# A change to a kernel

A Trainium2 kernel in Tile. Each change is traced through the code before it is run; then its result is given, and at the end why.

## The inputs

From the reference program:

~~~python
D_MODEL = 1024
BATCH = 1
SEQ = 2048
DEPTH = 2
DEC_BATCH = 8
DEC_SEQ = 1
PAST_LEN = 16384
PAGE_SIZE = 128
D_MIX = D_MODEL
BRANCH_W = D_MIX // 4
RET_HEADS = 4
RET_HEAD_DIM = BRANCH_W // RET_HEADS
HGRN_HEADS = 4
HGRN_HEAD_DIM = BRANCH_W // HGRN_HEADS
S5_CH_PER_GROUP = 16
S5_GROUPS = BRANCH_W // S5_CH_PER_GROUP
S5_STATE = 64
M2_HEAD_DIM = 64
M2_HEADS = BRANCH_W // M2_HEAD_DIM
M2_GROUPS = 2
M2_STATE = 64
M2_CONV = 4
M2_CONV_CH = BRANCH_W + 2 * M2_GROUPS * M2_STATE
CHUNK = 64
ROPE_BASE = 10000.0
EPS = 1e-6
EXP_CLIP = 60.0
PROJ_SIZES = (BRANCH_W, BRANCH_W, BRANCH_W, BRANCH_W,
              BRANCH_W, BRANCH_W, BRANCH_W, BRANCH_W,
              BRANCH_W, BRANCH_W,
              BRANCH_W, M2_CONV_CH, M2_HEADS)
PROJ_TOTAL = sum(PROJ_SIZES)
kernel_name = "hybrid_ret_hgrn2_s5_ssd_step"
_first_inputs = setup_inputs
_narrow_inputs = setup_inputs
~~~

The reference program's inputs, by name, type and shape:

~~~text
x_prompt: float32 [1, 2048, 1024]
x_sample: float32 [8, 1, 1024]
state_ret: float32 [2, 8, 4, 64, 64]
state_hgrn: float32 [2, 8, 4, 64, 64]
state_s5_re: float32 [2, 8, 16, 64]
state_s5_im: float32 [2, 8, 16, 64]
state_m2_ssm: float32 [2, 8, 4, 64, 64]
state_m2_conv: float32 [2, 8, 3, 512]
norm_w: float32 [2, 1024]
w_in: float32 [2, 1024, 3332]
ret_norm_w: float32 [2, 256]
hgrn_lb_logits: float32 [2, 256]
hgrn_norm_w: float32 [2, 256]
s5_A_re: float32 [2, 16, 64]
s5_A_im: float32 [2, 16, 64]
s5_log_dt: float32 [2, 16]
s5_B_re: float32 [2, 16, 64, 16]
s5_B_im: float32 [2, 16, 64, 16]
s5_C_re: float32 [2, 16, 16, 64]
s5_C_im: float32 [2, 16, 16, 64]
s5_D: float32 [2, 256]
s5_glu_w: float32 [2, 256, 256]
s5_glu_b: float32 [2, 256]
m2_conv_w: float32 [2, 4, 512]
m2_conv_b: float32 [2, 512]
m2_dt_bias: float32 [2, 4]
m2_A_log: float32 [2, 4]
m2_D: float32 [2, 4]
m2_norm_w: float32 [2, 256]
w_out: float32 [2, 1024, 1024]
final_norm_w: float32 [1024]
~~~

## The kernel

This version passes the check below. Parts that the changes do not touch are left out, as marked.

~~~python
import copy
import math
from contextlib import ExitStack
import numpy as np
import concourse.bass as bass
import concourse.tile as tile
from concourse import mybir
from concourse._compat import with_exitstack
F32 = mybir.dt.float32
F32R = mybir.dt.float32r
BF16 = mybir.dt.bfloat16
I32 = mybir.dt.int32
AF = mybir.ActivationFunctionType
ALU = mybir.AluOpType
AX = mybir.AxisListType
PSUM = bass.MemoryType.PSUM
DRAM = bass.MemoryType.DRAM
P = 128
D = 1024
KT = 8
TB = 512
WPRI = 100
SPRI = -100
DPRI = -50
MPRI = 0
NPRI = 50
SB = 1
SH = 0
DB = 0
DH = 0
GS = 'rpdmwf'
KS_LAST = (0, 2, 1, 3)
EPRI = 100
FPRI = 300
XPRI = 0
UV = ()
DW = 4
NWR = 6
NWH = 5
NXN = 2
NBIG = 10
NHALF = 10
NMIX = 8
NGP = 4
NMP = 4
NHN = 8
NACT = 2
EPS = 1e-6
E60 = math.exp(60.0)
PAST_LEN = 16384
ROPE_BASE = 10000.0
C_RQ, C_RV, C_GQ, C_GI, C_SU, C_SG, C_MZ, C_XBC, C_DT = 0, 512, 1024, 1536, 2048, 2304, 2560, 2816, 3328
PROJ = 3332
M_ID, M_TRI, M_STR, M_ONE, M_BLK, M_GS, M_S4, M_SB, M_GD, M_SEL, M_K8, M_R4, M_GM, M_D7, M_W = (
    0, 128, 256, 384, 512, 514, 516, 548, 580, 581, 709, 773, 901, 1413, 1429)
def rotary_tables(pos):
    half = 32
    inv = (1.0 / (np.float32(ROPE_BASE) ** (np.arange(half, dtype=np.float32) / np.float32(half)))).astype(np.float32)
    ang = (pos.astype(np.float32)[:, None] * inv[None, :]).astype(np.float32).astype(np.float64)
    return np.cos(ang), np.sin(ang)
def shape_constants(seq):
    h = np.arange(4, dtype=np.float64)
    log_gamma = np.log1p(-(2.0 ** (-5.0 - h)))
    t = np.arange(seq)
    cos, sin = rotary_tables(t)
    up = np.exp(log_gamma[None, :] * ((t % P) + 1)[:, None])
    dn = np.exp(log_gamma[None, :] * (P - 1 - t % P)[:, None]) * (64.0 ** -0.5)
    g = np.concatenate([up, dn], axis=1)
    rot = np.concatenate([g[:, :, None] * cos[:, None, :], g[:, :, None] * sin[:, None, :]], axis=1)
    rot = rot.reshape(seq, 512).astype(np.float32)
    cd, sd = rotary_tables(np.full((8,), PAST_LEN))
    gd = np.concatenate([np.ones(4), np.full(4, 64.0 ** -0.5)])
    rotd = np.concatenate([gd[None, :, None] * cd[:, None, :], gd[None, :, None] * sd[:, None, :]], axis=1)
    rotd = rotd.reshape(8, 512).astype(np.float32)
    m = np.zeros((P, M_W), np.float32)
    i = np.arange(P)
    m[:, M_ID : M_ID + P] = np.eye(P)
    m[:, M_TRI : M_TRI + P] = i[:, None] <= i[None, :]
    m[:, M_STR : M_STR + P] = i[:, None] > i[None, :]
    m[:, M_ONE : M_ONE + P] = 1.0
    m[:, M_BLK] = i < 64
    m[:, M_BLK + 1] = i >= 64
    for hd in range(4):
        m[:, M_GM + hd * P : M_GM + (hd + 1) * P] = np.exp(-log_gamma[hd] * P) * (i[:, None] <= i[None, :])
    for pr in range(2):
        m[:, M_GS + pr] = np.exp(log_gamma[2 * pr + i // 64] * P)
    m[:, M_D7 : M_D7 + 16] = (i[:, None] // 16 == 7) & (i[:, None] % 16 == np.arange(16)[None, :])
    m[:, M_S4 : M_S4 + 32] = (i // 4)[:, None] == np.arange(32)[None, :]
    m[:, M_SB : M_SB + 32] = (i // 4)[:, None] == (np.arange(32) // 4)[None, :]
    m[:, M_GD] = np.exp(log_gamma[(i // 4) % 4])
    m[:, M_K8 : M_K8 + 64] = 8.0 * (np.arange(64) + 1)[None, :]
# ... lines 92 to 101 stand in the diff
    nc = tc.nc
    V, G, S, T = nc.vector, nc.gpsimd, nc.scalar, nc.tensor
    E = lambda k: G if k in GS else V
    DEPTH = A["w_in"].shape[0]
    SEQ = A["x_prompt"].shape[1]
    NB = SEQ // TB
    x_in = A["x_prompt"][0]
    dbg = A.get("dbg")
    def pool(name, bufs, **kw):
        return ctx.enter_context(tc.tile_pool(name=name, bufs=bufs, **kw))
    cp = pool("const", 1)
    lp = pool("layer", 1)
    hnp = pool("hn", NHN)
    wrp = pool("wraw", NWR)
    whp = pool("whl", NWH)
    xnp = pool("xn", NXN)
    mxp = pool("mix", NMIX)
    bigp = pool("big", NBIG)
    halfp = pool("half", NHALF)
    u8p = pool("u8", 1)
    smp = pool("small", 2)
    gps = pool("gps", NGP, space=PSUM)
    mps = pool("mps", NMP, space=PSUM)
    drp = pool("dram", 1, space=DRAM)
    uid = [0]
    alt = [""]
    AB, AH = {"s": SB, "d": DB}, {"s": SH, "d": DH}
    def nm(s):
        uid[0] += 1
        return f"{s}_{uid[0]}"
    def big(shape=(P, 1024), dt=F32):
        if alt[0] and AB[alt[0]]:
            return smp.tile(list(shape), dt, name=nm("big"), tag="big" + alt[0], bufs=AB[alt[0]])
        return bigp.tile(list(shape), dt, name=nm("big"), tag="big")
    def half(shape=(P, 512), dt=F32):
        if alt[0] and AH[alt[0]]:
            return smp.tile(list(shape), dt, name=nm("half"), tag="half" + alt[0], bufs=AH[alt[0]])
        return halfp.tile(list(shape), dt, name=nm("half"), tag="half")
    def small(shape, tag, dt=F32, bufs=None):
        bufs = bufs or (1 if tag.startswith("d_") else 2)
        return smp.tile(list(shape), dt, name=nm(tag), tag=tag, bufs=bufs)
    class Scratch:
        def __init__(self, dt=F32):
            self.t, self.o = half(), 0
        def __call__(self, shape):
            n = int(np.prod(shape[1:]))
            v = self.t[: shape[0], self.o : self.o + n]
            self.o += n
            assert self.o <= 512
            if len(shape) > 2:
                names = " ".join(f"a{i}" for i in range(len(shape) - 1))
                v = v.rearrange(f"p ({names}) -> p {names}", **{f"a{i}": k for i, k in enumerate(shape[1:])})
            return v
    def junk():
        return smp.tile([P, 512], BF16, name=nm("junk"), tag="junk", bufs=1)
    def mbank():
        return mps.tile([P, 512], F32, name=nm("mb"), tag="mb")
    def ctile(shape, name, dt=F32):
        return cp.tile(list(shape), dt, name=name, tag=name)
    def ltile(shape, name, dt=F32, bufs=1):
        return lp.tile(list(shape), dt, name=nm(name), tag=name, bufs=bufs)
    mats = ctile([P, M_W], "mats")
    x_first = [big() for _ in range(4)]
    nw_rows = half([P, P])[0:8]
    with tc.high_priority(offset=2000):
        nc.sync.dma_start(x_first[0], x_in[0:P, :])
        nc.sync.dma_start(mats[:, 0:P], A["c_mats"][:, 0:P])
        nc.sync.dma_start(nw_rows, A["norm_w"][0].rearrange("(a p) -> a p", p=P))
        nc.sync.dma_start(x_first[1], x_in[P : 2 * P, :])
    with tc.high_priority(offset=XPRI):
# ... lines 172 to 178 stand in the diff
    strict = mats[:, M_STR : M_STR + P]
    ones = mats[:, M_ONE : M_ONE + P]
    blk2 = mats[:, M_BLK : M_BLK + 2]
    gM = mats[:, M_GM : M_GM + 512].rearrange("p (a r t) -> p a r t", a=2, r=2)
    hAs = [ctile([P, 2, P], f"hAb{i}") for i in range(2)]
    zbH, zbM = ctile([P, 2, TB], "zbH"), ctile([P, 2, TB], "zbM")
    hHs = [ctile([P, 2, P], f"hHb{i}") for i in range(2)]
    for z in [zbH, zbM] + hHs + hAs:
# ... lines 187 to 192 stand in the diff
            yield r, slice(64 * r, 64 * r + 64)
    def rsqrt(out, ss, n, inv):
        p = ss.shape[0]
        ms, xh, t = [small([P, 8], f"rs{i}")[:p, :n] for i in range(3)]
        V.tensor_scalar(ms, ss, inv, EPS, ALU.mult, ALU.add)
        V.tensor_scalar(xh, ss, -0.5 * inv, -0.5 * EPS, ALU.mult, ALU.add)
        V.tensor_scalar(out.bitcast(I32), ms.bitcast(I32), -0.5, 1597463007.0, ALU.mult, ALU.add)
        for _ in range(3):
            V.tensor_tensor(t, out, out, ALU.mult)
            V.tensor_tensor(t, t, xh, ALU.mult)
            V.scalar_tensor_tensor(out, t, 1.5, out, ALU.add, ALU.mult)
    x_mid = [drp.tile([SEQ, D], F32, name=f"xmid{i}", tag=f"xmid{i}") for i in range(DEPTH)]
    s5c = [[drp.tile([P, 1024], F32, name=f"s5c{i}_{j}", tag=f"s5c{i}_{j}") for j in range(7)] for i in range(DEPTH)]
    def s5_load(l, j):
        t = big()
        nc.sync.dma_start(t, s5c[l][j])
        return t
    hA = hH = hM = None
    carry = None
    convc = None
    class Layer:
        pass
    def load_layer(L):
        l = L.l
        rows = half([P, P])[0:56]
        A_ = A
        nc.sync.dma_start(rows[0:8], A_["norm_w"][l].rearrange("(a p) -> a p", p=P))
        nc.sync.dma_start(rows[8:10], A_["ret_norm_w"][l].rearrange("(a p) -> a p", p=P))
        nc.sync.dma_start(rows[10:12], A_["hgrn_norm_w"][l].rearrange("(a p) -> a p", p=P))
        nc.sync.dma_start(rows[12:14], A_["m2_norm_w"][l].rearrange("(a p) -> a p", p=P))
        nc.sync.dma_start(rows[14:18], A_["m2_conv_b"][l].rearrange("(a p) -> a p", p=P))
        nc.sync.dma_start(rows[18:34], A_["m2_conv_w"][l].rearrange("k (a p) -> (k a) p", p=P))
        nc.sync.dma_start(rows[34:36], A_["s5_glu_b"][l].rearrange("(a p) -> a p", p=P))
        nc.sync.dma_start(rows[36 : 36 + 2 * DEPTH], A_["hgrn_lb_logits"].rearrange("l (a p) -> (l a) p", p=P))
        nc.sync.dma_start(rows[40:48], A_["s5_A_re"][l].rearrange("(q r) p -> q (r p)", r=2))
        nc.sync.dma_start(rows[48:56], A_["s5_A_im"][l].rearrange("(q r) p -> q (r p)", r=2))
        if DEPTH == 1:
            nc.sync.dma_start(rows[38:40], A_["hgrn_lb_logits"].rearrange("l (a p) -> (l a) p", p=P))
        yield 4
        ps = mbank()
        T.transpose(ps[:, :56], rows, mats[:56, M_ID : M_ID + 56])
        vt = ltile([P, 56], "vt", bufs=2)
        V.tensor_copy(vt, ps[:, :56])
        L.vt = vt
        L.norm = vt[:, 0:8]
        L.ret_w, L.hgrn_w, L.m2_w = vt[:, 8:10], vt[:, 10:12], vt[:, 12:14]
        L.conv_b, L.conv_w, L.glu_b = vt[:, 14:18], vt[:, 18:34], vt[:, 34:36]
        L.are, L.aim = vt[:, 40:48], vt[:, 48:56]
        lbt = ltile([P, 4], "lbt", bufs=2)
        lb_calc(vt[:, 36 : 36 + 2 * DEPTH].rearrange("p (l a) -> p l a", a=2), l, lbt[:, 0:2], lbt[:, 2:4], P, 2)
        L.lb, L.olb = lbt[:, 0:2], lbt[:, 2:4]
        m2 = ltile([P, 12], "m2c", bufs=2)
        nc.sync.dma_start(m2[:, 0:4], A["m2_dt_bias"][l].partition_broadcast(P))
        nc.sync.dma_start(m2[:, 4:8], A["m2_A_log"][l].partition_broadcast(P))
        nc.sync.dma_start(m2[:, 8:12], A["m2_D"][l].partition_broadcast(P))
        S.activation(m2[:, 4:8], m2[:, 4:8], AF.Exp)
        V.tensor_scalar(m2[:, 4:8], m2[:, 4:8], -1.0, None, ALU.mult)
        L.dtb, L.mA, L.mD = m2[:, 0:4], m2[:, 4:8], m2[:, 8:12]
        L.ready = True
    def load_gw(L):
        gw = half([P, 2, 256])
        nc.sync.dma_start(gw, A["s5_glu_w"][L.l].rearrange("(k p) n -> p k n", p=P))
        return gw
    def cmul(outr, outi, ar, ai, br, bi, shape, neg_i=False):
        wide = int(np.prod(shape[1:])) >= 256
        e = E('w') if wide else V
        t2 = tmp_c(shape)
        V.tensor_tensor(outr, ar, br, ALU.mult)
        e.tensor_tensor(t2, ai, bi, ALU.mult)
        V.tensor_tensor(outr, outr, t2, ALU.subtract)
        t3, t4 = outi, tmp_c(shape)
        V.tensor_tensor(t3, ar, bi, ALU.mult)
        e.tensor_tensor(t4, ai, br, ALU.mult)
        if neg_i:
            names = " ".join(f"a{i}" for i in range(len(shape) - 1))
            fl = lambda t: t.rearrange(f"p {names} -> p ({names})") if len(shape) > 2 else t
            V.scalar_tensor_tensor(fl(outi), fl(t3), -1.0, fl(t4), ALU.mult, ALU.subtract)
        else:
            V.tensor_tensor(outi, t3, t4, ALU.add)
    def tmp_c(shape):
# ... lines 273 to 287 left out
    def exp_poly(out, x, n, scr):
        xc, k, acc = [scr([P, n]) for _ in range(3)]
        ki = scr([P, n]).bitcast(I32)
# ... lines 291 to 301 left out
    def sincos(sn, cn, hi, lo, shape, keep=True):
        n = tmp_c(shape)
        r = tmp_c(shape) if keep else hi
        V.tensor_tensor(n, hi, lo, ALU.add)
# ... lines 306 to 313 left out
        V.tensor_tensor(r, r, lo, ALU.add)
# ... lines 315 to 323 left out
    def s5_setup(L):
# ... lines 325 to 330 left out
        lv = ldt.rearrange("p (q r) -> p q r", r=2)
        ldq = sc([P, 8])
        V.tensor_copy(ldq[0:64], lv[0:64, :, 0])
        V.tensor_copy(ldq[64:128], lv[64:128, :, 1])
# ... lines 335 to 410 left out
        for ri, name in ((0, "s5_C_re"), (1, "s5_C_im")):
            for hf in range(2):
# ... lines 413 to 418 left out
                T.transpose(ps[:, :P], cin.rearrange("p a b -> p (a b)"), ident)
# ... lines 420 to 427 left out
        ps = mbank()
# ... lines 429 to 432 left out
        for hf in range(2):
# ... lines 434 to 437 left out
            G.memset(ctz, 0.0)
            G.memset(gtile[:, 1], 0.0)
# ... lines 440 to 444 left out
            q4 = slice(4 * hf, 4 * hf + 4)
# ... lines 446 to 450 left out
            for ri in range(2):
                bt = half()
                ps = mbank()
                for q in range(4):
                    T.transpose(ps[:, q * P : (q + 1) * P], ep[:, ri, q].rearrange("p m c -> p (m c)"), ident)
                S.copy(bt, ps)
# ... lines 457 to 485 left out
        for tt in range(4):
# ... lines 487 to 492 left out
    def norm_first(hn):
        ps = mbank()
# ... lines 495 to 498 left out
        for tt, xt in enumerate(x_first):
# ... lines 500 to 502 left out
            rss.append(rs)
        for tt, xt in enumerate(x_first):
            tsl = slice(tt * P, (tt + 1) * P)
            rs = rss[tt]
            V.tensor_scalar(xt, xt, rs, None, ALU.mult)
            for k4 in range(2):
                ps = mbank()
                for i in range(4):
                    kt = 4 * k4 + i
                    T.transpose(ps[:, i * P : (i + 1) * P], xt[:, kt * P : (kt + 1) * P], ident)
# ... lines 513 to 518 left out
    def norm_block(L, rows, rs, hn):
# ... lines 520 to 528 left out
        for k2 in range(KT // 2):
# ... lines 530 to 534 left out
            for j in range(2):
                kt = 2 * k2 + j
                ps = mbank()
                for tt in range(4):
                    T.transpose(ps[:, tt * P : (tt + 1) * P], xt[:, tt, j * P : (j + 1) * P], ident)
# ... lines 540 to 542 left out
                hn.append(h)
# ... lines 544 to 546 left out
    def gemm(lhs, w, c0, mode, evac, dec=None, tail=None, ks=(0, 1, 2, 3), late=False):
        n = 256 + (4 if tail is not None else 0)
        per = 2 if (mode == "T" and tail is None) else 1
# ... lines 550 to 553 left out
        def load(ki):
            k2 = ks[ki]
            with tc.high_priority(offset=WPRI):
# ... lines 557 to 562 left out
                S.copy(hl[:, 0, :, :n], raw[:, :, :n])
                V.tensor_tensor(hl[:, 1, :, :n], raw[:, :, :n], hl[:, 0, :, :n].bitcast(F32), ALU.subtract)
            hls.append(hl)
            raws.append(raw)
# ... lines 567 to 619 left out
    def gemm_wide(lhs, w, c0, evac, dec=None, ks=tuple(range(KT)), pre=None, lead=2):
# ... lines 621 to 623 left out
        def load(kt):
            with tc.high_priority(offset=WPRI):
# ... lines 626 to 628 left out
                S.copy(hl[:, 0, 0:512], raw[:, 0:512])
                V.tensor_tensor(hl[:, 1, 0:512], raw[:, 0:512], hl[:, 0, 0:512].bitcast(F32), ALU.subtract)
            raws.append(raw)
            hls.append(hl)
# ... lines 633 to 651 left out
        for tt in range(4):
# ... lines 653 to 665 left out
    def mix_store(B, kt0, srcs, wcol):
        for k2 in range(2):
            yield B.free(kt0 + k2)
            ps = mbank()
            for tt in range(4):
                T.transpose(ps[:, tt * P : (tt + 1) * P], srcs(tt)[:, k2 * P : (k2 + 1) * P], ident)
# ... lines 672 to 675 left out
    def head_post(ob, gate, og):
        sq = half([P, 4, 2, 64])
        S.activation(sq, ob, AF.Square)
# ... lines 679 to 682 left out
        V.tensor_tensor(og, ob, gate, ALU.mult)
# ... lines 684 to 713 left out
    def collect(total, f):
        st = {}
        def g(n, bank):
            if not st:
                st["t"], st["o"] = half()[0:8], 0
            t = st["t"][:, st["o"] : st["o"] + n]
            S.copy(t, bank[0:8, :n])
            for j in range(1, 4):
                V.tensor_tensor(t, t, bank[32 * j : 32 * j + 8, :n], ALU.add)
            st["o"] += n
            if st["o"] == total:
                f(st["t"][:, :total])
        return g
    class Dec:
        def __init__(self, L, src):
            self.L, self.l, self.src = L, L.l, src
            self.d = {n: dram([8, c], f"pd_{n}") for n, c in
                      (("q", 256), ("k", 256), ("rv", 256), ("rg", 256), ("gq", 256), ("gf", 256), ("gi", 256), ("gg", 256),
                       ("su", 256), ("sg", 256), ("mz", 256), ("xm", 256), ("xD", 256), ("dt", 4), ("dA", 4), ("o0", 256), ("o1", 256), ("o2", 256), ("o3", 256))}
# ... lines 733 to 754 left out
        def chunk(self, name):
            def two(a, b):
# ... lines 757 to 760 left out
            def rq(t):
                t1, t2, rotd = half()[0:8], half()[0:8], half()[0:8]
# ... lines 763 to 766 left out
                V.tensor_tensor(v4(t2), v4(t), tb[:, 1, :, None, :].to_broadcast([8, 8, 2, 32]), ALU.mult)
                V.tensor_tensor(v4(t)[:, :, 0, :], v4(t1)[:, :, 0, :], v4(t2)[:, :, 1, :], ALU.subtract)
                V.tensor_tensor(v4(t)[:, :, 1, :], v4(t1)[:, :, 1, :], v4(t2)[:, :, 0, :], ALU.add)
                two("q", "k")(t)
            def su(t):
                self.put("su", t)
# ... lines 773 to 812 left out
            f = {"rq": rq, "rv": two("rv", "rg"), "gf": two("gf", "gq"), "gi": two("gi", "gg"), "su": su, "sg": sg, "xbc": xbc, "mz": mz}[name]
            return lambda: self.hn, collect({"su": 256, "sg": 256, "mz": 260}.get(name, 512), f)
# ... lines 815 to 818 left out
        def update(self, state, out, decay, k, v32, q, extra=None):
            st, kv = big([P, 16, 64]), big([P, 16, 64])
            nc.sync.dma_start(st, state.rearrange("b h (x k) v -> (b h x) k v", k=16))
# ... lines 822 to 828 left out
            E('c').tensor_tensor(kv, k[:, :, None].to_broadcast(sh), v[:, 0:64][:, None, :].to_broadcast(sh), ALU.mult)
            if decay is None:
                decay = v[:, 64:65]
            if decay.shape[1] == 1:
                V.scalar_tensor_tensor(st, st, decay, kv, ALU.mult, ALU.add)
            else:
                V.tensor_tensor(st, st, decay[:, :, None].to_broadcast(sh), ALU.mult)
                V.tensor_tensor(st, st, kv, ALU.add)
            nc.sync.dma_start(out.rearrange("b h (x k) v -> (b h x) k v", k=16), st)
            E('c').tensor_tensor(kv, st, q[:, :, None].to_broadcast(sh), ALU.mult)
# ... lines 839 to 868 left out
        def mix_H(self):
# ... lines 870 to 880 left out
            q, fr, v = self.load("gq", "d_q", 128), self.load("gf", "d_f", 128), self.load("gi", "d_v32", 32)
# ... lines 882 to 917 left out
        def mix_S(self):
# ... lines 919 to 930 left out
            uv = self.d["su"].rearrange("b (q r c) -> r b q c", r=2, c=16)
# ... lines 932 to 951 left out
            for r in range(2):
                sl = slice(64 * r, 64 * r + 64)
# ... lines 954 to 960 left out
            for i in range(2):
                T.transpose(ps[0:64, i * P : (i + 1) * P], xn[:, i].rearrange("p b q -> p (b q)"), ident)
# ... lines 963 to 968 left out
            nc.sync.dma_start(ud[:, 0], self.d["su"])
# ... lines 970 to 1006 left out
        def out(self, hf, last):
            def f(t):
                cs = slice(hf * 512, hf * 512 + 512)
# ... lines 1010 to 1013 left out
                if last and hf == 1:
# ... lines 1015 to 1020 left out
                    for i in range(2):
                        fw = half()[0:8]
                        c2 = slice(i * 512, i * 512 + 512)
# ... lines 1024 to 1027 left out
    def gemm_A(L, B):
        w = A["w_in"][L.l]
        dec = B.dec and B.dec.chunk("rq")
        def rotate(ps, rt):
            t1, t2 = half(), half()
# ... lines 1033 to 1035 left out
            V.tensor_tensor(v4(t2), v4(ps), tb[:, 1, :, None, :].to_broadcast([P, 8, 2, 32]), ALU.mult)
            qk = half()
            E('r').tensor_tensor(v4(qk)[:, :, 0, :], v4(t1)[:, :, 0, :], v4(t2)[:, :, 1, :], ALU.subtract)
            E('r').tensor_tensor(v4(qk)[:, :, 1, :], v4(t1)[:, :, 1, :], v4(t2)[:, :, 0, :], ALU.add)
            return qk
        row = lambda tt: A["c_rot"][B.b * TB + tt * P : B.b * TB + (tt + 1) * P, :]
# ... lines 1042 to 1047 left out
        B.qk = lambda tt, i: qkw[tt][:, i * P : (i + 1) * P]
        B.rv, B.rg = big([P, 4, 256]), big([P, 4, 256])
        def ev2(tt, ps):
            S.copy(B.rv[:, tt, :], ps[:, 0:256])
            S.activation(B.rg[:, tt, :], ps[:, 256:512], AF.Silu)
        yield from gemm_wide(B.hn, w, C_RV, ev2, dec=B.dec and B.dec.chunk("rv"))
        yield from gemm_wide(B.hn, w, C_RQ, ev1, dec=dec, pre=pre1)
    def mix_A(L, B):
        nonlocal hA
        qfs, sms, obs, hold, ogs = {}, {}, {}, {}, []
        def trans(tt):
            ps = mbank()
            for i in range(4):
                T.transpose(ps[:, i * P : (i + 1) * P], B.qk(tt, i), ident)
            qfs[tt] = half()
            S.copy(qfs[tt], ps)
# ... lines 1064 to 1083 left out
            zi[2] += 1
            hn_ = hAs[zi[2] % 2]
            for p in range(2):
                for r, sl in halves():
                    V.scalar_tensor_tensor(hn_[sl, p, sl], hA[sl, p, sl], mats[sl, M_GS + p : M_GS + p + 1],
                                           sp[sl, p * 64 : (p + 1) * 64], ALU.mult, ALU.add)
            hA = hn_
        def inter(tt):
            if tt % 2 == 0:
                obs[tt // 2] = mbank()
            ob = obs[tt // 2]
            for p in range(2):
                oc = (tt % 2) * 256 + p * P
                T.matmul(ob[:, oc : oc + P], qfs[tt][:, p * P : (p + 1) * P], hold[tt][:, p, :], start=(tt % 2 == 0 and p == 0), stop=False)
        def mixed(tt):
            ob = obs[tt // 2]
            for p in range(2):
                oc = (tt % 2) * 256 + p * P
                for r in range(2):
                    h = 2 * p + r
                    for u in range(2):
                        T.matmul(ob[64 * u : 64 * u + 64, oc + r * 64 : oc + (r + 1) * 64], sms[tt][:, h * P + 64 * u : h * P + 64 * u + 64],
                                 B.rv[:, tt, h * 64 : (h + 1) * 64], start=False, stop=(tt % 2 == 1 and h == 3))
            if tt % 2 == 1:
                og = half([P, 4, 2, 64])
                head_post(ob.rearrange("p (t a v) -> p t a v", t=4, a=2),
                          B.rg[:, tt - 1 : tt + 1, :].rearrange("p x (b a v) -> p (x b) a v", b=2, a=2), og)
                ogs.append(og.rearrange("p t a v -> p (t a v)"))
        trans(0)
        for tt in range(5):
            yield 2
            if tt < 4:
                scores(tt)
            if tt > 0:
                mixed(tt - 1)
            if tt < 4:
                state(tt)
                inter(tt)
            if tt < 3:
                trans(tt + 1)
        yield 3
        yield from mix_store(B, 0, lambda tt: ogs[tt // 2][:, (tt % 2) * 256 : (tt % 2) * 256 + 256], L.ret_w)
        if B.last:
            save_heads("p_ret", B.l, hA)
    def gemm_H(L, B):
        w = A["w_in"][L.l]
        B.gq, B.gf, B.gk = big([P, 2, TB]), big([P, 2, TB]), big([P, 2, TB])
        def ev1(m, ps):
            S.activation(B.gf[:, m, :], ps, AF.Sigmoid)
            S.activation(B.gk[:, m, :], ps, AF.Sigmoid, scale=-1.0)
            ex = half()
            V.scalar_tensor_tensor(ex, B.gf[:, m, :], E60, B.gk[:, m, :], ALU.mult, ALU.min)
            V.scalar_tensor_tensor(B.gf[:, m, :], ex, L.lb[:, m : m + 1], B.gf[:, m, :], ALU.mult, ALU.add)
            V.tensor_scalar(B.gk[:, m, :], B.gk[:, m, :], L.olb[:, m : m + 1], None, ALU.mult)
        B.gi, B.gg = big([P, 4, 256]), big([P, 4, 256])
        if B.prev is None:
            yield from gemm(B.hn, w, C_GI, "T", lambda b2, ps: S.copy(B.gi[:, 2 * b2 : 2 * b2 + 2, :], ps), late=True)
            yield from gemm(B.hn, w, C_GI + 256, "T", lambda b2, ps: S.activation(B.gg[:, 2 * b2 : 2 * b2 + 2, :], ps, AF.Silu))
        dec = B.dec and B.dec.chunk("gf")
        yield from gemm(B.hn, w, C_GQ + 256, "F", ev1, dec=dec)
        yield from gemm(B.hn, w, C_GQ, "F", lambda m, ps: S.activation(B.gq[:, m, :], ps, AF.Silu), dec=dec)
        if B.prev is None:
            return
        dec = B.dec and B.dec.chunk("gi")
        def ev2(tt, ps):
            S.copy(B.gi[:, tt, :], ps[:, 0:256])
            S.activation(B.gg[:, tt, :], ps[:, 256:512], AF.Silu)
        yield from gemm_wide(B.hn, w, C_GI, ev2, dec=dec)
    def mix_H(L, B):
        nonlocal hH
        q, f, k = B.gq, B.gf, B.gk
        pr = big([P, 2, TB])
        E('p').tensor_tensor(pr, q, k, ALU.mult)
        V.tensor_tensor(q, q, f, ALU.mult)
        yield 2
        dps = mbank()
        for tt in range(4):
            for p in range(2):
                T.matmul(dps[:, tt * 4 + 2 * p : tt * 4 + 2 * p + 2], pr[:, p, tt * P : (tt + 1) * P], blk2, start=True, stop=True)
        dg = small([P, 4, 2, 2], "h_dg")
# ... lines 1164 to 1171 stand in the diff
            nb = TB // (2 * h)
            if l == 0:
                ntot = half([P, 2, nb])
            elif l < 3:
                if l == 1:
                    t12 = half([P, 384])
                ntot = (t12[:, 0:256] if l == 1 else t12[:, 256:384]).rearrange("p (a b) -> p a b", a=2)
            else:
                ntot = small([P, 2, nb], f"h_t{l}", bufs=1)
# ... lines 1181 to 1187 stand in the diff
                ps = mbank()
                for j in range(8):
                    for u in range(2):
                        su = slice(64 * u, 64 * u + 64)
                        T.matmul(ps[su, j * 64 : (j + 1) * 64], k[:, j // 4, (j % 4) * P + 64 * u : (j % 4) * P + 64 * u + 64],
                                 qz[:, :, j * 64 + 32 * u : j * 64 + 32 * u + 32], start=True, stop=True)
            else:
                for p in range(2):
                    ps = mbank()
                    for tt in range(4):
                        c = (p * 4 + tt) * 64
                        T.matmul(ps[0:64, tt * P : (tt + 1) * P], k[:, p, tt * P : tt * P + 64], qz[:, :, c : c + 64], start=True, stop=True)
                    pss.append(ps)
            for p in range(2):
                qv = q[:, p, :].rearrange("p (b two h) -> p b two h", two=2, h=h)
                kv = k[:, p, :].rearrange("p (b two h) -> p b two h", two=2, h=h)
                tv = tot[:, p, :].rearrange("p (b two) -> p b two", two=2)
                V.tensor_tensor(qv[:, :, 1, :], qv[:, :, 1, :], tv[:, :, 0:1].to_broadcast([P, nb, h]), ALU.mult)
                V.tensor_tensor(kv[:, :, 0, :], kv[:, :, 0, :], tv[:, :, 1:2].to_broadcast([P, nb, h]), ALU.mult)
                V.tensor_tensor(ntot[:, p, :], tv[:, :, 0], tv[:, :, 1], ALU.mult)
# ... lines 1208 to 1220 stand in the diff
        yield 3
        ogs, kTs = [], []
        for t0 in (0, 2):
            kps = mbank()
            for j in range(2):
                for p in range(2):
                    T.transpose(kps[:, j * 256 + p * P : j * 256 + (p + 1) * P], k[:, p, (t0 + j) * P : (t0 + j + 1) * P], ident)
            kTs.append(half())
            S.copy(kTs[-1], kps)
        for tt in range(4):
            yield 1
            t2, kT = tt % 2, kTs[tt // 2]
            if t2 == 0:
                ob = mbank()
            for p in range(2):
                oc = t2 * 256 + p * P
                T.matmul(ob[:, oc : oc + P], q[:, p, tt * P : (tt + 1) * P], hH[:, p, :], start=(t2 == 0 and p == 0), stop=False)
            for p in range(2):
# ... lines 1239 to 1247 stand in the diff
                    c = p * P + 64 * r
                    T.matmul(sp[sl, p * 64 : (p + 1) * 64], kT[:, t2 * 256 + c : t2 * 256 + c + 64], B.gi[:, tt, c : c + 64],
                             start=True, stop=True)
            zi[1] += 1
            hn_ = hHs[zi[1] % 2]
            for p in range(2):
                for r, sl in halves():
                    c = slice(64 * r, 64 * r + 64)
                    V.scalar_tensor_tensor(hn_[sl, p, c], hH[sl, p, c], tot[sl, p, tt : tt + 1],
                                           sp[sl, p * 64 : (p + 1) * 64], ALU.mult, ALU.add)
            hH = hn_
            if t2 == 1:
                og = half([P, 4, 2, 64])
                head_post(ob.rearrange("p (t a v) -> p t a v", t=4, a=2),
                          B.gg[:, tt - 1 : tt + 1, :].rearrange("p x (b a v) -> p (x b) a v", b=2, a=2), og)
                ogs.append(og.rearrange("p t a v -> p (t a v)"))
        B.hdone = True
        yield 5
        yield from mix_store(B, 2, lambda tt: ogs[tt // 2][:, (tt % 2) * 256 : (tt % 2) * 256 + 256], L.hgrn_w)
        if B.last:
            save_heads("p_hgrn", B.l, hH)
    def gemm_S(L, B):
        w = A["w_in"][L.l]
        u = big([P, 4, 256])
        B.U = u8p.tile([P, 1024], F32, name=nm("U"), tag="u8")
        def ev1(b2, ps):
            S.copy(u[:, 2 * b2 : 2 * b2 + 2, :], ps)
            for tt in (2 * b2, 2 * b2 + 1):
                nc.sync.dma_start(B.U[32 * tt : 32 * tt + 32, :].rearrange("j (s c) -> j s c", s=4), u[:, tt, :])
        yield from gemm(B.hn, w, C_SU, "T", ev1, dec=B.dec and B.dec.chunk("su"))
        B.sg = big([P, 2, TB])
        yield from gemm(B.hn, w, C_SG, "F", lambda m, ps: S.activation(B.sg[:, m, :], ps, AF.Silu), dec=B.dec and B.dec.chunk("sg"))
    def mix_S(L, B):
        nonlocal carry
        U2 = big([P, 16, 64])
        S.copy(U2.rearrange("j g (s c) -> j s g c", s=4), B.U.rearrange("j (s g c) -> j s g c", s=4, g=16))
        yield 2
        uT = big([P, 16, 64])
        for hb in range(2):
            ps = mbank()
            for i in range(4):
                g = hb * 8 + 2 * i
                T.transpose(ps[:, i * P : (i + 1) * P], U2[:, g : g + 2, :].rearrange("p g x -> p (g x)"), ident)
            pv = ps.rearrange("p (i j r) -> p i r j", i=4, r=2)
            uv = uT[:, hb * 8 : hb * 8 + 8, :].rearrange("p (i a) j -> p i a j", a=2)
            for g2, sg in halves():
                for r, sl in halves():
                    (V.tensor_copy if 2 * r + g2 in UV else S.copy)(uv[sl, :, g2, :], pv[sg, :, r, :])
        binc = [s5_load(L.l, j).rearrange("p (a q x) -> p a q x", a=2, q=4) for j in range(2)]
        yield 3
        bre, bim = mbank(), mbank()
        for ri, bk in ((0, bre), (1, bim)):
            for q in range(8):
                for r in range(2):
                    T.matmul(bk[64 * r : 64 * r + 64, q * 64 : (q + 1) * 64], binc[q // 4][:, ri, q % 4, 64 * r : 64 * r + 64],
                             uT[:, 2 * q + r, :], start=True, stop=True)
        def s5_out(qh):
            tq, cq = big([P, 2, 4, P]), big([P, 2, 4, P])
            for hb in range(2):
                nc.sync.dma_start(tq[:, hb], s5c[L.l][2 + hb][:, 512 * qh : 512 * qh + 512].rearrange("p (g x) -> p g x", g=4))
                nc.sync.dma_start(cq[:, hb], s5c[L.l][4 + hb][:, 512 * qh : 512 * qh + 512].rearrange("p (g x) -> p g x", g=4))
            return tq, cq
        tcs = s5_load(L.l, 6).rearrange("p (a q j) -> p a q j", a=2, q=8)
        tc_ = tcs[:, 0].rearrange("p q j -> p (q j)")
        ts_ = tcs[:, 1].rearrange("p q j -> p (q j)")
        a, b_, c, d = half(), half(), half(), half()
        V.tensor_tensor(a, bre, tc_, ALU.mult)
        V.tensor_tensor(d, bre, ts_, ALU.mult)
        V.tensor_tensor(b_, bim, ts_, ALU.mult)
        V.tensor_tensor(c, bim, tc_, ALU.mult)
        E('s').tensor_tensor(a, a, b_, ALU.add)
        E('t').tensor_tensor(c, c, d, ALU.subtract)
        v3 = lambda t: t.rearrange("p (q j) -> p q j", q=8)
        gr, gi = v3(b_), v3(d)
        for dst, src, ci in ((gr, a, 0), (gi, c, 1)):
            for q in range(8):
                V.tensor_tensor_scan(dst[:, q, :], L.r8[:, q : q + 1].to_broadcast([P, 64]), src[:, q * 64 : (q + 1) * 64],
                                     carry[:, ci, q : q + 1], ALU.mult, ALU.add)
        X = big([P, 2, 8, 64])
        cn = small([P, 2, 8], "s5_carry")
# ... lines 1328 to 1332 left out
        E('f').tensor_tensor(f, gi, tcs[:, 1], ALU.mult)
        V.tensor_tensor(e, e, f, ALU.subtract)
        V.tensor_tensor(gr, gr, tcs[:, 1], ALU.mult)
        E('f').tensor_tensor(gi, gi, tcs[:, 0], ALU.mult)
        V.tensor_tensor(gr, gr, gi, ALU.add)
        for i, src in enumerate((e, gr)):
            V.tensor_copy(cn[:, i], src[:, :, 63])
            for r, sl in halves():
                S.copy(X[64 * i : 64 * i + 64, r, :, 1:64], src[sl, :, 0:63])
# ... lines 1342 to 1346 left out
        for qh in range(2):
# ... lines 1348 to 1355 left out
            for q2 in range(2):
                for r in range(2):
                    g4 = 2 * q2 + r
                    for i in range(2):
                        for hb in range(2):
                            q = 4 * hb + 2 * qh + q2
                            lhs = uT[:, 2 * q + r, :] if i else X[:, r, q, :]
                            T.matmul(ps[64 * hb : 64 * hb + 64, g4 * P : (g4 + 1) * P], lhs, (tq if i else cq)[:, hb, g4], start=(i == 0), stop=(i == 1))
            S.copy(Y[:, :, qh * 64 : qh * 64 + 64].rearrange("p t (g c) -> p g t c", g=4), ps.rearrange("p (g t c) -> p g t c", g=4, c=16))
# ... lines 1365 to 1367 left out
        for th in range(2):
            ps = mbank()
            for t in range(4):
                T.transpose(ps[:, t * P : (t + 1) * P], Y[:, 7 - 4 * th - t, :], ident)
            S.activation(gy.rearrange("p h (j t) -> p t h j", t=8)[:, 4 * th : 4 * th + 4], ps.rearrange("p (t h j) -> p t h j", t=4, h=2),
                         AF.Gelu_apprx_tanh)
        E('g').tensor_tensor(B.sg, B.sg, gy, ALU.mult)
        yield 2
        for mo in range(2):
# ... lines 1377 to 1385 left out
            E('l').tensor_tensor(mt[:, 1, :], sg, mt[:, 0, :].bitcast(F32), ALU.subtract)
# ... lines 1387 to 1410 left out
        B.xm, B.Bm, B.Cm = xc[0], xc[1][:, 0, :], xc[1][:, 1, :]
        B.mz = big([P, 4, 256])
        B.dtp = small([P, 4, 4], "m_dtp")
# ... lines 1414 to 1426 left out
        S.activation(ax, ax, AF.Exp, scale=-1.0)
# ... lines 1428 to 1437 left out
    def mix_M(L, B):
        nonlocal hM
        xm, Bm, cz = B.xm, B.Bm, zbM
        for g, sl in halves():
            S.copy(cz[sl, g, :], B.Cm[sl])
# ... lines 1443 to 1454 left out
        def masks(tt):
            mms[tt] = [half(dt=F32R) for _ in range(2)]
            for i in range(2):
                E('m').tensor_tensor(mms[tt][i].rearrange("p (h t) -> p h t", h=4), tri[:, None, :].to_broadcast([P, 4, P]),
# ... lines 1459 to 1470 left out
        def first(tt):
            tsl = slice(tt * P, (tt + 1) * P)
            tps = mbank()
            for j in range(2):
                T.transpose(tps[:, j * P : (j + 1) * P], xm[:, j, tsl], ident)
            T.transpose(tps[:, 256:384], Bm[:, tsl], ident)
            xb = half([P, 384])
            S.copy(xb, tps[:, 0:384])
# ... lines 1479 to 1488 left out
            lv = lm.rearrange("p (g h t) -> p g h t", g=2, h=2)
            V.tensor_tensor(lv, lv, cbm[:, :, None, :].to_broadcast([P, 2, 2, P]), ALU.mult)
# ... lines 1491 to 1494 left out
        def second(tt):
            nonlocal hM, ss, og2
            tsl = slice(tt * P, (tt + 1) * P)
            xb, xmT, lm, vv = w_.pop(tt)
            ob = mbank()
            for h in range(4):
                for u in range(2):
                    T.matmul(ob[64 * u : 64 * u + 64, h * 64 : (h + 1) * 64], lm[:, h * P + 64 * u : h * P + 64 * u + 64],
# ... lines 1503 to 1507 left out
            for g in range(2):
                T.matmul(ob[:, 256 + g * P : 256 + (g + 1) * P], cz[:, g, tsl], hM.rearrange("p a v -> p (a v)"), start=True, stop=True)
# ... lines 1510 to 1517 left out
            V.tensor_tensor(ogv, ob[:, 256:512].rearrange("p (h v) -> p h v", h=4),
                            ec[:, 0, tt, :][:, :, None].to_broadcast([P, 4, 64]), ALU.mult)
            V.tensor_tensor(og, og, ob[:, 0:256], ALU.add)
# ... lines 1521 to 1531 left out
            ogs.append(og)
        masks(0)
        for tt in range(5):
# ... lines 1535 to 1545 left out
    def out_proj(L, B, src, dst, last, parts=(0, 1)):
# ... lines 1547 to 1557 left out
        def evac(hf):
            cs = slice(hf * 256, hf * 256 + 256)
            def ev(b2, ps):
# ... lines 1561 to 1575 left out
                for h2 in (3, 0, 1, 2):
# ... lines 1577 to 1579 left out
                    nc.sync.dma_start(view(A["y_prompt"][0], slice(h2 * 256, h2 * 256 + 256)), x0)
            return ev
        def evac_wide(hf):
            cs = slice(hf * 512, hf * 512 + 512)
# ... lines 1584 to 1587 left out
            def ev(tt, ps):
# ... lines 1589 to 1605 left out
                for i in range(2):
                    view = lambda d, c: d[B.b * TB + (tt - 1 + i) * P : B.b * TB + (tt + i) * P, c]
                    for h2 in (1, 0):
                        c2 = slice(h2 * 512, h2 * 512 + 512)
# ... lines 1610 to 1626 left out
        else:
            gens = []
            for hf in range(4):
                if hf % 2 == 0:
                    dec = B.dec and B.dec.out(hf // 2, last)
                gens.append(gemm(B.mix, w, hf * 256, "T", evac(hf), dec=dec, ks=(0, 1, 3, 2), late=hf == 3))
            for g in gens[:2]:
                for k2 in range(3):
                    drain(B.st["ahm"[k2]])
                    next(g)
                    yield
            drain(B.st["s"])
# ... lines 1639 to 1647 left out
    def save_ssm(l):
        for g in range(2):
            nc.sync.dma_start(A["p_ssm"][l, 0, 2 * g : 2 * g + 2].rearrange("a n v -> n a v"), hM[64 * g : 64 * g + 64])
        ps = mbank()
        T.transpose(ps[:12, 0:P], convc.rearrange("p i m -> p (i m)"), ident)
# ... lines 1653 to 1655 left out
    def save_s5(l):
        ps = mbank()
        T.transpose(ps[:16, 0:P], carry.rearrange("p a q -> p (a q)"), ident)
# ... lines 1659 to 1662 left out
    def zeroed(t):
        G.memset(t, 0.0)
# ... lines 1665 to 1686 left out
    def spawn(lane, gen, pri=0, alt_="", most=9):
        st = Stream(gen, pri, alt_, most)
        lanes[lane].append(st)
        return st
    def front(names):
        out = []
        for n in names:
            while lanes[n] and lanes[n][0].done:
                lanes[n].pop(0)
            if lanes[n] and lanes[n][0].can() and lanes[n][0].ready <= clock[0]:
                out.append(lanes[n][0])
        return sorted(out, key=lambda st: st.ready)
    def tick():
        clock[0] += 1
        for names, most in (("msah", 2), ("defp", 1)):
            for st in front(names)[:most]:
                st.step()
    def drain(*streams):
        for _ in range(10000):
            left = [st for st in streams if st is not None and not st.done]
# ... lines 1707 to 1709 left out
            for n in lanes:
                while lanes[n] and lanes[n][0].done:
                    lanes[n].pop(0)
                if lanes[n] and any(st in left for st in lanes[n]) and lanes[n][0].can():
                    heads.append(lanes[n][0])
            assert heads
            min(heads, key=lambda st: st.ready).step()
# ... lines 1717 to 1728 left out
    for l in range(DEPTH):
        L = Layer()
        L.l, L.ready, L.s5_ready = l, False, False
        layers.append(L)
    blocks = []
    for i in range(nblk):
        B = Blk()
        B.l, B.b = i // NB, i % NB
        B.last = B.b == NB - 1
        B.L = layers[B.l]
        B.mix = [None] * 8
        B.prev = blocks[-1] if blocks else None
        blocks.append(B)
        B.hn, B.st, B.used = [], {}, set()
# ... lines 1743 to 1759 left out
    def begin(ph, B):
        B.st[ph] = spawn(ph, mixer(ph, B), most=9)
    def begin_dec(B, which):
        for ph in which:
            d = copy.copy(B.dec)
            d.wait = lambda: B.st["s"].done
            f = {"a": d.mix_A, "h": d.mix_H, "s": d.mix_S, "m": d.mix_M}[ph]
            B.st["d" + ph] = spawn("d" if ph in "am" else "e", f(), DPRI, "d")
        if "s" not in which:
            return
        def mix_all():
            yield lambda: all(B.st["d" + ph].done for ph in "ahms")
            yield from B.dec.mix_all()
        B.st["dO"] = spawn("f", mix_all(), DPRI, "d")
    def finish(B, *more, parts=(0, 1)):
        if not (B.l == DEPTH - 1 and B.last):
            drain(*B.st.values())
# ... lines 1777 to 1780 left out
    with tc.manual_schedule(engines={mybir.EngineType.PE}):
        B = blocks[0]
        B.hn = [hnp.tile([P, 2, TB], F32R, name=nm("hn"), tag="hn") for _ in range(KT)]
# ... lines 1784 to 1800 left out
        for i, B in enumerate(blocks):
            nxt = blocks[i + 1] if i + 1 < nblk else None
            if nxt is None:
                run(gemm_A(B.L, B))
                run(gemm_H(B.L, B))
                drain(*B.prev.st.values())
# ... lines 1807 to 1846 left out
            if B.b == 1 and B.l + 1 < DEPTH:
                load = spawn("p", load_layer(layers[B.l + 1]), SPRI, "s")
                def after(B):
                    C = blocks[blocks.index(B) + 1]
                    yield lambda: B.st["ds"].done and "a" in C.st and C.st["a"].done
# ... lines 1852 to 1860 left out
def kernel(**inputs):
# ... lines 1862 to 1865 left out
    rot, rotd, mats, lvl = shape_constants(seq)
    arrays, aps = {}, {}
    feed = {n: np.ascontiguousarray(inputs[n]) for n in _INS}
    feed.update(c_rot=rot, c_rotd=rotd, c_mats=mats, c_lvl=lvl)
# ... lines 1870 to 1881 left out
~~~

## The check

Each version is built for the chip and then run in the instruction-level simulator with its race detector on. The run must end, and the outputs must be finite and agree with the reference within bounds. A version can fail by a data race, a semaphore race, a deadlock, NaN or inf, wrong values, a read of memory that it has not written, or a refusal by the build. The simulator fills memory that was never written with NaN and refuses most reads of bytes that still belong to an earlier tile. Tile gives a tile its slot at its first write; tiles of one tag take their slots in the order in which the code first writes them, while other ready work may be reordered; a deadlock over slots is found when the kernel is built.

## Change 1, to the kernel above

~~~diff
--- before.py
+++ after.py
@@ -92,10 +92,10 @@
     m[:32, M_R4 : M_R4 + P] = np.arange(32)[:, None] == (i // 4)[None, :]
     m[:16, M_SEL : M_SEL + P] = np.arange(16)[:, None] == (i % 16)[None, :]
     lv = []
-    for l in range(7):
+    for l in range(6):
         hb = 1 << l
-        lo = np.arange(max(64 >> l, 1)) * 2 * hb
-        lv.append((i[:, None] >= lo[None, :]) & (i[:, None] < lo[None, :] + hb))
+        lo = np.arange(32 >> l) * 2 * hb
+        lv.append((i[:, None] % 64 >= lo[None, :]) & (i[:, None] % 64 < lo[None, :] + hb))
     return rot, rotd, m, np.concatenate(lv, axis=1).astype(np.int32)
 @with_exitstack
 def trunk_kernel(ctx: ExitStack, tc: tile.TileContext, A: dict):
@@ -172,7 +172,7 @@
         for tt in range(2, 4):
             nc.sync.dma_start(x_first[tt], x_in[tt * P : (tt + 1) * P, :])
     nc.sync.dma_start(mats[:, P:M_W], A["c_mats"][:, P:M_W])
-    lvl = ctile([P, 127], "lvl", I32)
+    lvl = ctile([P, 63], "lvl", I32)
     nc.sync.dma_start(lvl, A["c_lvl"])
     ident = mats[:, M_ID : M_ID + P]
     tri = mats[:, M_TRI : M_TRI + P]
@@ -187,6 +187,8 @@
         G.memset(z, 0.0)
     strict_r = ctile([P, P], "strict_r", F32R)
     V.tensor_copy(strict_r, strict)
+    id64 = ctile([P, 64], "id64")
+    V.tensor_tensor(id64, ident[:, 0:64], ident[:, 64:P], ALU.add)
     zi = [0, 0, 0]
     def halves():
         for r in range(2):
@@ -1164,8 +1166,8 @@
         V.tensor_copy(dg, dps[:, 0:16].rearrange("p (t a r) -> p t a r", t=4, a=2))
         st = [big([P, 8, P]) for _ in range(2)]
         for p in range(2):
-            E('d').tensor_tensor(st[p].rearrange("p (t r) x -> p t r x", r=2), ident[:, None, None, :].to_broadcast([P, 4, 2, P]),
-                            dg[:, :, p, :][:, :, :, None].to_broadcast([P, 4, 2, P]), ALU.mult)
+            E('d').tensor_tensor(st[p][:, :, 0:64].rearrange("p (t r) x -> p t r x", r=2), id64[:, None, None, :].to_broadcast([P, 4, 2, 64]),
+                            dg[:, :, p, :][:, :, :, None].to_broadcast([P, 4, 2, 64]), ALU.mult)
         tot = f
         for l in range(7):
             h = 1 << l
@@ -1181,7 +1183,8 @@
             qz = zbH
             for r, sl in halves():
                 S.copy(qz[sl, r, :].rearrange("p (b h) -> p b h", h=h), q[sl].rearrange("p a (b two h) -> p (a b) two h", two=2, h=h)[:, :, 1, :])
-            stv = [t.rearrange("p c (b two h) -> p c b two h", two=2, h=h)[:, :, :, 1, :] for t in st]
+            if l < 6:
+                stv = [t[:, :, 0:64].rearrange("p c (b two h) -> p c b two h", two=2, h=h)[:, :, :, 1, :] for t in st]
             yield 2
             pss = []
             if l < 6:
@@ -1208,13 +1211,10 @@
             tot = ntot
             if l < 6:
                 nu = 32 // h
-                lo = 128 - (128 >> l)
-                for u in range(2):
-                    su = slice(64 * u, 64 * u + 64)
-                    mv = lvl[su, lo + nu * u : lo + nu * u + nu][:, None, :, None].to_broadcast([64, 8, nu, h])
-                    for p in range(2):
-                        V.copy_predicated(stv[p][su, :, nu * u : nu * u + nu, :], mv,
-                                          ps[su, p * 256 : p * 256 + 256].rearrange("p (c b h) -> p c b h", c=8, h=h))
+                lo = 64 - (64 >> l)
+                mv = lvl[:, lo : lo + nu][:, None, :, None].to_broadcast([P, 8, nu, h])
+                for p in range(2):
+                    V.copy_predicated(stv[p], mv, ps[:, p * 256 : p * 256 + 256].rearrange("p (c b h) -> p c b h", c=8, h=h))
             else:
                 for p in range(2):
                     S.copy(st[p][0:64, :, 64:128], pss[p][0:64].rearrange("p (c x) -> p c x", c=8))
@@ -1239,9 +1239,9 @@
                 oc = t2 * 256 + p * P
                 for r in range(2):
                     h = 2 * p + r
-                    for u in range(2):
-                        T.matmul(ob[64 * u : 64 * u + 64, oc + r * 64 : oc + (r + 1) * 64], st[p][:, tt * 2 + r, 64 * u : 64 * u + 64],
-                                 B.gi[:, tt, h * 64 : (h + 1) * 64], start=False, stop=(t2 == 1 and h == 3))
+                    for u, sk, x in ((0, 0, 0), (1, 64, 0), (1, 0, 64)):
+                        T.matmul(ob[64 * u : 64 * u + 64, oc + r * 64 : oc + (r + 1) * 64], st[p][sk : sk + 64, tt * 2 + r, x : x + 64],
+                                 B.gi[sk : sk + 64, tt, h * 64 : (h + 1) * 64], start=False, stop=(t2 == 1 and h == 3))
             sp = mbank()
             for p in range(2):
                 for r, sl in halves():
~~~

### Trace

1. Hunks in order.
- H1: `c_lvl` is built from 6 levels with `lo = arange(32>>l)*2*hb` and rows taken `% 64`.
- H2: the `lvl` tile goes from [128,127] to [128,63] I32.
- H3: new const `id64` [128,64] = `ident[:,0:64] + ident[:,64:128]` on VectorE.
- H4: the diagonal write to `st[p]` (tag "big", [128,8,128]) covers columns 0:64 only.
- H5: `stv` views columns 0:64, for l<6 only.
- H6: one 128-partition `copy_predicated` per p replaces two 64-partition ones; `lo = 64-(64>>l)`.
- H7: per head three matmuls with K=64 replace two with K=128, into PSUM tile `ob` (tag "mb").

2. H1/H2 widths. 32+16+8+4+2+1 = 63, the tile width. Kernel offsets: l=0 gives lo=0, nu=32; l=1 gives lo=32, nu=16; l=3 gives lo=56, nu=4; l=5 gives lo=62, nu=1, column 62. These are the cumulative offsets of the table, and the last index is 62 < 63. The old table at level l, column nu*u+b, marked rows from (nu*u+b)*2h = 64u + b*2h. With `i % 64` the new column b marks the same rows in both halves, so the mask is equivalent.

3. H3. `ident` is `mats[:, 0:128]`, loaded by the DMA `mats[:, 0:P]` earlier in the code, and Tile orders the read behind it. Both SBUF inputs start at partition 0, so they do not form the pair with different start quadrants that can hang VectorE. The neighbour `V.tensor_copy(strict_r, strict)` touches other tiles. Result: id64[i, i%64] = 1. Growth is 256 B per partition, and `lvl` shrinks by 64×4 = 256 B, so the const pool is about unchanged.

4. H4. 'd' is in `GS = 'rpdmwf'`, so the write runs on GpSimd. `id64`, `dg` and `st` are all SBUF, which is legal. The output is [128,4,2,64] with a row step of 128 elements. It writes st[i, c, i%64] = dg and zero elsewhere in columns 0:64. Columns 64:128 are no longer initialised.

5. Who writes columns 64:128 before they are read? Level 6 does `S.copy(st[p][0:64, :, 64:128], pss[p][0:64]...)`, which covers partitions 0:64 for all 8 c. Partitions 64:128 × columns 64:128 are never written. The reads in H7 are:
- (u=0, sk=0, x=0): rows 0:64, columns 0:64.
- (1, 64, 0): rows 64:128, columns 0:64.
- (1, 0, 64): rows 0:64, columns 64:128.

No read touches the unwritten corner, so the suspicion of a stale read closes on the triple list.

6. H5/H6 shapes. At l=0, `stv[p]` is [128,8,32,1]; at l=5 it is [128,8,1,32]. The mask is [128,8,nu,h]. The source has 256 columns as c=8, b=256/(8h)=32/h=nu. All three agree. Destination, mask and PSUM source start at partition 0, and only one input is in PSUM. The level matmuls write `ps[su, j*64:(j+1)*64]` for j=0..7 and u=0,1, so all 512 columns of all 128 partitions are written before the read. The half u of `ps` now lands in columns 0:64 of its own partitions, matching local key index against local query index. At l=6 `stv` is not used, since the else branch copies into `st` directly.

7. H7 arithmetic. The old output for queries 0:64 summed keys 0:128 with the lower block zero; the new one sums keys 0:64 only, which is equal. The old output for queries 64:128 summed keys 0:128. The new one is the diagonal block (keys 64:128, stored at columns 0:64, with `B.gi[64:128]`) plus the cross block (keys 0:64, columns 64:128, with `B.gi[0:64]`). lhsT and rhs start on the same partition in each triple, as the tile position requires. The values agree if the writes execute one after another.

8. Accumulation flags. At t2=0, p=0 the matmul has `start=True` and clears the bits of the bank on all 128 partitions, writing columns 0:128. At p=1 it overwrites columns 128:256 where the bits are clear. The H7 matmuls use `start=False` and add onto set bits. At t2=1 columns 256:512 follow the same course. `stop=True` now sits on three matmuls at t2=1, h=3, two of them on the same region; the Trainium skill ("PSUM — Partial Sum Buffer") states that the last flag has no observable effect on hardware. Whether the builder objects to accumulating after a stop is not visible in the printed lines, and the verdict does not rest on it.

9. Tile positions of the new matmuls. With K=64 the row tile comes from the operands' start partition. For tt=0, p=0, r=0:
- A: rows 0:64, output partitions 0:64, columns 0:64.
- B: rows 64:128, output partitions 64:128, columns 0:64.
- C: rows 0:64, output partitions 64:128, columns 0:64.

Do B and C conflict? They are issued back to back, from different row tiles (64 and 0), and write the same bank, the same quadrants 2 and 3 and the same 64 fp32 columns. The Trainium skill ("TensorE: Matmul & The Clock Gate") states that matmuls start and end in program order, but that matmuls in distinct row groups run concurrently, starting a few nanoseconds apart. Program order therefore does not keep B's writes apart from C's. The PSUM page cited in step 8 adds that two TensorE writes from different row tiles of one tiling mode into one bank × quadrant raise the collision error at four or more columns, and that software must synchronise them.

10. Does anything separate B from C? Both are TensorE instructions on one tile `ob`. Tile gives two TensorE instructions queue order only, which does not suffice across row tiles. No wait, drain or other instruction stands between them in the triple loop. `manual_schedule(engines={PE})` concerns issue order and adds no completion wait in the printed lines. The old code used all 128 rows in each matmul, so this pairing is new. It recurs for every r, p and tt: first at tt=0, h=0, in the middle at tt=2, h=1 (columns 64:128), last at tt=3, h=3 (columns 448:512), 16 times per block. A followed by B also changes row tile within the bank, on different quadrants; B and C overlap fully and are the firm case.

11. Remaining places. The `sp` matmuls read `kT` and `B.gi` over 128 partitions and are untouched. The count of `mbank()` and `big()` allocations is unchanged, so slot pressure stays as it was. The removed second `copy_predicated` carried only Tile-generated dependencies, which the merged instruction inherits over the union of partitions.

12. Weighing. Tables, shapes, initialised regions and arithmetic all close. A fault that stays open is the unsynchronised pair B, C from row tiles 64 and 0 writing the same bank and quadrants of `ob`. It is present on every schedule and is met in the first `mix_H`. A builder complaint over the repeated stop flag is possible but unsupported by the printed lines. The forecast is a PSUM bank conflict reported as a data race.

Verdict before the run: it fails with a data race (chance of passing: 14 in 100).

### Result

The version failed with a data race.

~~~text
PsumBankConflict: PSUM bank conflict (core 0): PE WRITE(mb_309_1773) and the earlier PE WRITE(mb_309_1773) both use PSUM bank 1, partitions 64-95, and nothing orders them: the earlier instruction is PE instruction #742 and engine PE is only synchronized with PE instructions through #704. PSUM collision: two Tensor Engine matmuls from different row tiles (stationary operands at SBUF partitions 64 and 0, tiling mode 64x64) write the same PSUM bank quadrant (partitions 64-127 and 64-127) without ordering. The PE array runs different row tiles of one tiling mode concurrently; on trn2 this is NRT error 1004 (PSUM_COLLISION) at 4 or more fp32 columns per matmul and silently wrong sums at 1-2 columns.
Prior Instruction I-1777 :  PE Matmult out=[dt.float32@mb_309_1773_set+32768:[[512, 64], [1, 64]]] in=[dt.float32@big_48_301_set+65536:[[1024, 64], [1, 64]], dt.float32@big_133_971_set+65536:[[1024, 64], [1, 64]]] start_tensor_calc=False stop_tensor_calc=False tile_size=(64, 64) tile_position=(64, 64) 
Current Instruction I-1778 :  PE Matmult out=[dt.float32@mb_309_1773_set+32768:[[512, 64], [1, 64]]] in=[dt.float32@big_48_301_set:[[1024, 64], [1, 64]], dt.float32@big_133_971_set+64:[[1024, 64], [1, 64]]] start_tensor_calc=False stop_tensor_calc=False tile_size=(64, 64) tile_position=(0, 64) 
~~~

## Trying a fix

Steps 9 and 10 found this: I-1777 is B, I-1778 is C, `mb_309_1773` is `ob`, `big_133_971` is `st[p]`, and the row tiles are 64 and 0. A repair must contract both blocks in one matmul, so the lower diagonal block moves beside the cross block.

~~~diff
--- before.py
+++ after.py
@@ -1219,4 +1219,5 @@
                 for p in range(2):
                     S.copy(st[p][0:64, :, 64:128], pss[p][0:64].rearrange("p (c x) -> p c x", c=8))
+                    S.copy(st[p][64:128, :, 64:128], st[p][64:128, :, 0:64])
         yield 3
         ogs, kTs = [], []
@@ -1240,7 +1241,7 @@
                 for r in range(2):
                     h = 2 * p + r
-                    for u, sk, x in ((0, 0, 0), (1, 64, 0), (1, 0, 64)):
-                        T.matmul(ob[64 * u : 64 * u + 64, oc + r * 64 : oc + (r + 1) * 64], st[p][sk : sk + 64, tt * 2 + r, x : x + 64],
-                                 B.gi[sk : sk + 64, tt, h * 64 : (h + 1) * 64], start=False, stop=(t2 == 1 and h == 3))
+                    for u, ke in ((0, 64), (1, 128)):
+                        T.matmul(ob[64 * u : 64 * u + 64, oc + r * 64 : oc + (r + 1) * 64], st[p][0:ke, tt * 2 + r, 64 * u : 64 * u + 64],
+                                 B.gi[0:ke, tt, h * 64 : (h + 1) * 64], start=False, stop=(t2 == 1 and h == 3))
             sp = mbank()
             for p in range(2):
~~~

Every matmul into `ob` now starts at row 0, and output partitions 64:128 get one matmul over all 128 keys. Columns 64:128 of `st[p]` are fully written at level 6, after the last `copy_predicated`. No tile is added. The remaining risk is the 64-row matmul between 128-row ones in one bank; it starts at the same row, and in the failed run the first such matmul raised no complaint. A pass is likely. Chance of passing: 90 in 100.

The patched version passed the check.

The pass confirms, in the simulator and on no chip, the K=64 matmul on rows 0:64 among K=128 ones, the patched sums and the masks. The patch cures the fault: no stationary operand of a matmul into `ob` starts at row 64. It gives up one of the three matmuls per head and adds one `S.copy` per `p`. "A repair must contract both blocks in one matmul" is too strong: a completion wait between B and C, and another between C and the next head's B, would also keep the row tiles apart.

## Why change 1 failed

The rule comes from the message, and the Trainium skill ("PSUM — Partial Sum Buffer") agrees: TensorE writes from different row tiles of one tiling mode into one bank × quadrant are not kept apart by queue order and can collide, giving error 1004 at 4 or more fp32 columns. These write 64, so a chip would be harmed. The original kernel was protected by `st[p][:, ...]`: K=128, one row tile, and one matmul per output half.

The trace in hindsight. Step 9 decided it, and step 10 found no wait between the two matmuls. Step 3 is wrong that `V.tensor_copy(strict_r, strict)` touches other tiles: `strict` is a slice of `mats`, as `ident` is. Both instructions only read `mats`, so nothing turns on it.

Step 8 left the repeated `stop=True` to unseen builder behaviour: the build accepted it, but the simulated run ended before the repeat, and the patched version has no repeat on one region. Step 10's side remark on A then B was not reported, though that pair comes first; the patched version lacks it. The tables and masks of steps 2, 3 and 6 stand in the patched version. The three-matmul sums of step 7 were not run to the end. The corner of step 5 is now written and read, so that step's reading of it was not run to the end either.

To carry over. When a K=128 matmul is split into K=64 pieces whose operands start at different partitions, list each piece's row tile and output bank × quadrant. Two pieces from different row tiles of one tiling mode that write the same bank × quadrant can collide unless a completion wait or an explicit drain separates them.
